# A change to a kernel

A Trainium2 kernel in raw Bass. Each change is traced through the code before it is run; then its result is given, and at the end why.

## The inputs

From the reference program:

~~~python
D_MODEL = 1024
BATCH = 1
SEQ = 256
DEPTH = 2
D_FF = 2816
CHUNK = 128
A_GROUPS = 8
A_GROUP_DIM = 128
A_WIDTH = A_GROUPS * A_GROUP_DIM
B_HEAD_DIM = 64
B_WIDTH = D_MODEL
B_HEADS = B_WIDTH // B_HEAD_DIM
DECAY_LORA = 64
AAA_LORA = 64
MV_LORA = 32
GATE_WIDTH = 2 * D_MODEL
SHIFT_WIDTH_FIRST = 3 * B_WIDTH + DECAY_LORA + AAA_LORA
SHIFT_WIDTH_REST = SHIFT_WIDTH_FIRST + MV_LORA
IN_WIDTH_FIRST = GATE_WIDTH + 2 * A_WIDTH + SHIFT_WIDTH_FIRST
IN_WIDTH_REST = GATE_WIDTH + 2 * A_WIDTH + SHIFT_WIDTH_REST
NORM_EPS = 1e-6
LN_EPS = 1e-5
GN_EPS = 64e-5
_first_inputs = first_inputs
_narrow_inputs = first_inputs
N_MIXERS = 2
HEAD_DIM = 64
FOX_HEADS = D_MODEL // HEAD_DIM
DIL_HEADS = D_MODEL // HEAD_DIM
DIL_CONFIGS = ((128, 1), (512, 4), (2048, 16))
N_DIL_GROUPS = len(DIL_CONFIGS)
ROPE_THETA = 500000.0
ROPE_DIM = HEAD_DIM // 4
Q_BLOCK = 128
EPS = 1e-6
MACARON_WEIGHT = 0.5
N_SUBLAYERS = 3
N_FOX_LAYERS = (DEPTH + 1) // 2
N_DIL_LAYERS = DEPTH // 2
def setup_inputs(seed=0):
    out = dict(first_inputs(seed))
    for name, value in second_inputs(seed + 1).items():
        if name != "x":
            out[name + "_2"] = value
    return out
def setup_inputs(seed=0):
    import zlib
    import numpy as np
    out = dict(_drawn_inputs(seed))
    spreads = {}
    factors = {'mod_b_2': 8.0,
     'norm_g_2': 8.0,
     'fox_b_f_2': 2.909,
     'fox_q_g_2': 8.0,
     'fox_k_g_2': 8.0,
     'dil_q_g_2': 8.0,
     'dil_k_g_2': 8.0}
    for name, (base, spread) in spreads.items():
        noise = np.random.default_rng([zlib.crc32(name.encode()), seed]).standard_normal(out[name].shape)
        drawn = base * np.exp(spread * noise) if base else spread * noise
        out[name] = __import__('jax').numpy.asarray(drawn.astype(out[name].dtype))
    for name, factor in factors.items():
        out[name] = (out[name] * factor).astype(out[name].dtype)
    return out
~~~

## The kernel

This version passes the check below. Parts that the changes do not touch are left out, as marked.

~~~python
import numpy as np
import concourse.bass as bass
from concourse import mybir
F32 = mybir.dt.float32
F32R = mybir.dt.float32r
I32 = mybir.dt.int32
I8 = mybir.dt.int8
ALU = mybir.AluOpType
ACT = mybir.ActivationFunctionType
AX = mybir.AxisListType
P = 128
T = 256
D = 1024
DT = D // P
FF = 2816
FT = FF // P
HEADS = 16
HD = 64
CH = 128
NCH = T // CH
TPU = 16
HALF = TPU // 2
DOWN_UNITS = FT * DT // TPU
FFN_UNITS = FT + DOWN_UNITS
NORM_EPS = 1e-6
LN_EPS = 1e-5
GN_EPS = 64e-5
# ... lines 28 to 34 stand in the diff
AHEAD = 3
# ... lines 36 to 38 left out
    for _name, _n in (("ffn1_norm", 8), ("mix_norm", 8), ("ffn2_norm", 8), ("ln_g", 8), ("ln_b", 8),
                      ("mu", 26), ("a0", 8), ("v0", 8), ("k_k", 8), ("k_a", 8), ("r_k", 8),
                      ("gn_g", 8), ("gn_b", 8)):
        COL[_name, _l] = _at
        _at += _n
for _name, _n in (("final_norm", 8), ("norm_g", 48), ("fox_g", 2), ("dil_g", 6), ("inv_freq", 1)):
    COL[_name] = _at
    _at += _n
# ... lines 47 to 72 stand in the diff
    ends = [(2 * FT * e - 1) // HALF + 1 if e else 0 for e in (d, d + 1)]
    return range(*ends)
class Plan:
# ... lines 76 to 78 left out
        self.emptied = {"act": 0, "dve": 0}
# ... lines 80 to 85 left out
    def use(self, key, engine, at_once=True):
        self.uses[key] = (len(self.order), engine)
        self.order.append(key)
        if at_once:
            self.fill(key)
            self.empty(key)
    def empty(self, key):
        engine = self.uses[key][1]
# ... lines 94 to 100 left out
    def load_units(self, count=1):
        for _ in range(count):
            n = sum(kind == "unit" for kind, _ in self.items)
            self.item_of["unit", n] = len(self.items)
            self.items.append(("unit", n))
    def load_mod(self):
        self.item_of["mod", self.mods] = len(self.items)
        self.items.append(("mod", self.mods))
        self.mods += 1
def make_plan():
    p = Plan()
    def ffn(i):
# ... lines 113 to 123 stand in the diff
        p.stream(("mix", l), 37)
# ... lines 125 to 144 left out
        for s in range(4):
            p.use(("bonus", l, s), "dve")
        for s in range(4):
# ... lines 148 to 156 stand in the diff
                p.use(("y", l, c), "act", at_once=False)
            if a == "y":
                p.fill(("y", l, c))
                p.empty(("y", l, c))
# ... lines 161 to 169 stand in the diff
            if b and i == GATE_STEPS[0]:
# ... lines 171 to 190 left out
    for l in range(2):
# ... lines 192 to 209 left out
        p.stream(("out", 2 + l), 4)
# ... lines 211 to 236 stand in the diff
def ffn_norm(i):
    return (0, 2, 3, 5, 7, 9, 10, 12)[i]
PLAN = make_plan()
def build_program(nc, src, out):
    sem = {}
    def signal(name):
        sem[name] = nc.alloc_semaphore(name)
        return sem[name]
    at = [nc.sbuf_base + (-nc.sbuf_base) % 64]
    def place(name, shape, dt=F32, where=None):
        size = int(np.prod(shape[1:])) * (1 if dt == I8 else 4)
        size += -size % 32
        if where is None:
            where = at[0]
            at[0] += size
        return nc.alloc_sbuf_tensor_at(name, list(shape), dt, offset=where)
# ... lines 253 to 255 left out
    h = place("h_split", [P, 2, DT, T], F32R)
    pieces_at = at[0]
# ... lines 258 to 264 stand in the diff
    gain2 = place("modulated_gain", [P, 6, DT])
    gate2 = place("residual_gate", [P, 6, DT])
# ... lines 267 to 271 left out
    def over(name, shape, kb, dt=F32):
        return place(name, shape, dt, where=arena + int(kb * KB))
# ... lines 274 to 277 left out
    k_ = over("k", [P, DT, T], 8)
    v_ = over("v", [P, DT, T], 16)
    decay = over("decay", [P, NCH, D], 24)
    a_ = over("a", [P, DT, T], 32)
    kk = over("kk", [P, DT, T], 40)
    va = over("va", [P, DT, T], 48)
    u_ = over("u", [P, DT, T], 56)
    bonus = v_first
# ... lines 286 to 294 left out
    pair = over("pair", [P, 2, 2, T], 64)
# ... lines 296 to 311 stand in the diff
    yb_hi = over("yb_hi", [P, DT, T], 8, F32R)
# ... lines 313 to 319 stand in the diff
# ... lines 320 to 338 left out
    sv = nc.alloc_psum_tensor("solve_banks", [P, 5, 512], F32)
    def c_(name):
        a, n = CONST[name]
        return const[:, a:a + n]
    ident, mean_w, head_w, tri, mask = (c_(n) for n in ("ident", "mean", "head", "tri", "mask"))
    def col(name, i=0, l=None):
# ... lines 345 to 351 stand in the diff
# ... lines 352 to 356 left out
    lin_filled = signal("lin_filled")
    emptied = {"act": signal("emptied_by_act"), "dve": signal("emptied_by_dve")}
# ... lines 359 to 372 left out
    mod_summed = signal("mod_summed")
# ... lines 374 to 386 left out
    scaled = signal("scaled")
# ... lines 388 to 399 stand in the diff
# ... lines 400 to 493 left out
    def wait_filled(eng, key):
        eng.wait_ge(lin_filled, PLAN.filled[key])
        return lin[:, PLAN.uses[key][0] % 3, :]
    def wait_emptied(eng, key):
        _, engine, count = PLAN.uses[key]
        eng.wait_ge(emptied[engine], count)
# ... lines 500 to 512 left out
        l, sub = divmod(n - 7, 3)
# ... lines 514 to 524 left out
    with nc.Block() as block:
        @block.sync
        def _(sp):
# ... lines 528 to 577 left out
# ... lines 578 to 589 stand in the diff
            next_half = [0]
            def link(ins):
                steps[0] += 1
                ins.then_inc(act_step, 1)
                act.wait_ge(act_step, steps[0])
# ... lines 595 to 605 left out
            def square(key, in_):
# ... lines 607 to 611 left out
            def root(out_, in_):
# ... lines 613 to 640 left out
            def ffn(i):
                base = FFN_AT[i]
                norm(ffn_norm(i))
                for j in range(FT):
                    keep_ahead(base + 2 * j + 1)
                    bank = wait_filled(act, ("gu", i, j))
                    n = FT * i + j
                    if n >= 3:
                        wait_emptied(act, gu_key(n - 3))
                    nc.scalar.activation(silu[:, n % 3, :], bank[:, 0:T], ACT.Silu).then_inc(silu_ready, 1)
                    if j:
                        hidden_high(i, j - 1)
                hidden_high(i, FT - 1)
                for d in range(4):
                    halves = down_halves(d)
                    keep_ahead(base + 2 * FT + halves[1])
                    early_square(("down", i), d)
                    keep_ahead(base + 2 * FT + halves[-1])
# ... lines 659 to 773 left out
            def group_norm(stage, l, s):
                w = slice(2 * s, 2 * s + 2)
                if stage == "square":
                    wait_emptied(act, ("gmean", l, s))
                    nc.scalar.activation(k_[:, w, :], r_[:, w, :], ACT.Square).then_inc(group_squared, 1)
                elif stage == "root":
                    root(k_[:, w, :], k_[:, w, :])
                elif stage == "high":
                    act.wait_ge(yb_temp, 4 * l + s + 1)
                    nc.scalar.activation(yb_hi[:, w, :], r_[:, w, :], ACT.Copy).then_inc(yb_hi_ready, 1)
# ... lines 784 to 790 stand in the diff
                    if q:
                        act.wait_ge(scaled, q)
                    nc.scalar.activation(e_pos[:], cum, ACT.Exp)
                    nc.scalar.activation(e_neg[:], cum, ACT.Exp, scale=-1.0).then_inc(emptied["act"], 1)
                elif stage == "score0":
# ... lines 796 to 807 stand in the diff
            def attention(l):
# ... lines 809 to 816 left out
                half = base
# ... lines 818 to 890 left out
        def _(dve):
# ... lines 892 to 894 left out
            def link(ins):
                steps[0] += 1
                ins.then_inc(dve_step, 1)
                dve.wait_ge(dve_step, steps[0])
# ... lines 899 to 948 left out
            def mod_dot(m, t):
                item = PLAN.item_of["mod", m]
                n = 2 * m + t
                if t == 0:
                    dve.wait_ge(raw_loaded[item % RAW_SLOTS], 16 * (item // RAW_SLOTS + 1))
                w = raw[:, item % RAW_SLOTS, t * D:(t + 1) * D]
                V.tensor_tensor_reduce(out=w, in0=w, in1=c_rows[:], scale=1.0, scalar=mod[:, n:n + 1], op0=ALU.mult,
                                       op1=ALU.add, accum_out=mod[:, n:n + 1]).then_inc(mod_summed, 1)
# ... lines 957 to 961 left out
            def ffn(i):
                base = FFN_AT[i]
                norm(ffn_norm(i))
                for j in range(FT):
                    keep_ahead(base + 2 * j + 1)
                    n = FT * i + j
                    bank = wait_filled(dve, ("gu", i, j))
                    dve.wait_ge(silu_ready, n + 1)
                    if n >= 3:
# ... lines 971 to 977 stand in the diff
                        hidden_rest(i, j - 1)
                hidden_rest(i, FT - 1)
# ... lines 980 to 986 stand in the diff
                bank = pairs(wait_filled(dve, key))
                if factor is not None:
                    V.scalar_tensor_tensor(x[:, c:c + 2, :], bank, factor, x[:, c:c + 2, :], ALU.mult, ALU.add)\
                        .then_inc(emptied["dve"], 1)
                else:
                    V.scalar_tensor_tensor(x[:, c, :], bank[:, 0, :], gate2[:, which, c:c + 1], x[:, c, :],
                                           ALU.mult, ALU.add)
                    V.scalar_tensor_tensor(x[:, c + 1, :], bank[:, 1, :], gate2[:, which, c + 1:c + 2],
                                           x[:, c + 1, :], ALU.mult, ALU.add).then_inc(emptied["dve"], 1)
            def rwkv(l):
# ... lines 997 to 1066 left out
                for s in range(4):
                    roots[0] += 1
# ... lines 1069 to 1075 stand in the diff
                    bs = bs_b[:, 2 * s * CH:(2 * s + 2) * CH].rearrange("p (g t) -> p g t", g=2)
                    bank4 = bank.rearrange("p (g j t) -> p g j t", g=2, j=NCH)
# ... lines 1078 to 1080 left out
                    ins.then_inc(emptied["dve"], 1)
# ... lines 1082 to 1087 left out
                for s in range(4):
                    n = 4 * l + s
                    if s >= 2:
                        wait_filled(dve, ("bonus", l, s - 2))
                    for c in (2 * s, 2 * s + 1):
                        ins = V.scalar_tensor_tensor(pair[:, s % 2, c % 2, :], r_[:, c, :], col("r_k", c, l),
                                                     k_[:, c, :], ALU.mult, ALU.mult)
                    ins.then_inc(rk_ready, 1)
# ... lines 1096 to 1104 stand in the diff
                gates = base + 2 * 21
                solve("cum", l, 0)
                for c, i, a, b in SOLVE:
                    if a:
                        solve(a, l, c)
                    if b:
                        solve(b, l, c + 1)
# ... lines 1112 to 1120 stand in the diff
                        solve("cum", l, c + 2)
# ... lines 1122 to 1197 left out
            def bonus_of(l, s):
                bank = wait_filled(dve, ("bonus", l, s))
                w = slice(2 * s, 2 * s + 2)
                V.tensor_tensor(bonus[:, w, :], pairs(bank), v_[:, w, :], ALU.mult).then_inc(emptied["dve"], 1)
# ... lines 1202 to 1208 stand in the diff
                    if c >= 2:
# ... lines 1210 to 1256 stand in the diff
                        w = slice(64 * hh, 64 * hh + 64)
                        ins = V.tensor_scalar(s0[w, w], b4[w, 2 * P + 64 * hh:2 * P + 64 * hh + 64],
                                              state_scale[w, b:b + 1], None, ALU.mult)
                    ins.then_inc(rec_dve, 1)
                elif stage == "rhs1":
                    dve.wait_ge(rec_pe, 5 * q + 4)
# ... lines 1263 to 1269 stand in the diff
                norm(8 + 3 * l)
# ... lines 1271 to 1288 left out
                half = base
# ... lines 1290 to 1349 left out
                for hd in range(HEADS):
                    dve.wait_ge(probs_ready, HEADS * l + hd + 1)
                    lg = logits[hd % 2]
                    st = stat[:, hd % 2, :]
# ... lines 1354 to 1366 left out
            dve.wait_ge(consts_loaded, 64)
            dve.wait_ge(c_ready, 1)
            for l in range(2):
# ... lines 1370 to 1390 stand in the diff
            def bank_for(key):
                n = PLAN.uses[key][0]
                if n >= 3:
                    wait_emptied(pe, PLAN.order[n - 3])
                return lin[:, n % 3, :]
# ... lines 1396 to 1596 left out
                    two_tiles(proj + 8 + 2 * s, ("pb", l, s), (YB, YB))
# ... lines 1598 to 1613 left out
            def group_norm(stage, l, s):
                w = slice(2 * s, 2 * s + 2)
                if stage == "mean":
                    bank = bank_for(("gmean", l, s))
                    wait_emptied(pe, ("y", l, 2 * s + 1))
                    M(bank, head_w, r_[:, w, :], start=True, stop=True).then_inc(lin_filled, 1)
                elif stage == "var":
                    bank = bank_for(("gvar", l, s))
                    pe.wait_ge(group_squared, 4 * l + s + 1)
                    M(bank, head_w, k_[:, w, :], start=True, stop=True).then_inc(lin_filled, 1)
            def solve(stage, l, c):
                q, b = DT * l + c, c % 2
# ... lines 1626 to 1632 stand in the diff
                    for j in range(NCH):
                        ins = M(bank[:, j * (CH + 1):(j + 1) * (CH + 1)], decay[:, j, c * P:(c + 1) * P], tri,
# ... lines 1635 to 1703 stand in the diff
                        M(b4[:, 3 * P + 64 * hh:3 * P + 64 * hh + 64], akt(2 * hh + 1), v_tok(1, hh),
                          start=(hh == 0), stop=False, skip_group_check=True)
                    M(b4[:, 3 * P:4 * P], ar[:, b, 1, 0:CH], s0[:], start=False, stop=True, skip_group_check=True)\
                        .then_inc(rec_pe, 1)
# ... lines 1708 to 1714 stand in the diff
                    y = lin[:, PLAN.uses["y", l, c][0] % 3, :]
                    M(y[:, CH:2 * CH], s0[:], ar[:, b, 1, CH:2 * CH], start=True, stop=False, skip_group_check=True)
                    pe.wait_ge(rec_dve, 5 * q + 5)
                    for hh in range(2):
# ... lines 1719 to 1725 stand in the diff
# ... lines 1726 to 1728 left out
                half = base
                def finish_qk(g, c):
# ... lines 1731 to 1733 left out
                    M(bank, head_w, pieces[:, p % 2, :, :], start=True, stop=True).then_inc(lin_filled, 1)
# ... lines 1735 to 1825 left out
def constants():
    i = np.arange(P)
    const = np.zeros((P, NCONST), np.float32)
    def put(name, value):
        a, n = CONST[name]
        const[:, a:a + n] = value
    put("ident", np.eye(P))
    put("mean", 1.0 / D)
    put("head", i[:, None] // HD == i[None, :] // HD)
# ... lines 1835 to 1851 stand in the diff
# ... lines 1852 to 1884 left out
    def ffn(gate, up, w_down):
        stream.extend(units(zip(tiles(gate), tiles(up))))
        stream.extend(down(w_down))
# ... lines 1888 to 1892 left out
        pa, pb = tiles(a["w_proj_a"][l]), tiles(a["w_proj_b"][l])
# ... lines 1894 to 1919 left out
    def put(key, v):
        n = v.shape[-1] // P
        cols[:, COL[key]:COL[key] + n] = column(v)
# ... lines 1923 to 1963 left out
~~~

## The check

Each version is built for the chip and then run in the instruction-level simulator with its race detector on. The run must end, and the outputs must be finite and agree with the reference within bounds. A version can fail by a data race, a semaphore race, a deadlock, NaN or inf, wrong values, a read of memory that it has not written, or a refusal by the build. The simulator fills memory that was never written with NaN and refuses most reads of bytes that still belong to an earlier tile.

## Change 1, to the kernel above

~~~diff
--- before.py
+++ after.py
@@ -28,7 +28,8 @@
 DECAY_SCALE = float(np.exp(-0.5))
 NEG = -1e30
 GROUPS = 3
-LEVELS = (2, 4, 8, 16, 32, 64)
+SUB = CH // 2
+LEVELS = (1, 2, 4, 8, 16, 32)
 MOD_UNITS = 72
 RAW_SLOTS = 3
 SPLIT_SLOTS = 4
@@ -47,26 +48,27 @@
 NCOLS = _at
 CONST = {}
 _at = 0
-for _name, _n in (("ident", P), ("mean", P), ("head", P), ("tri", 129), ("mask", 2 * P), ("neg2", P), ("neg2t", P), ("one", 1), ("norm_eps", 1), ("ln_eps", 1)):
+for _name, _n in (("ident", P), ("mean", P), ("head", P), ("tri", 129), ("mask", 2 * P), ("ident_sub", SUB), ("norm_eps", 1), ("ln_eps", 1)):
     CONST[_name] = (_at, _n)
     _at += _n
 NCONST = _at
-FIRST_HALF = ("score0", "score1", "score2", "score3", "low", "z0", "p0", "t0", "z1", "p1", "t1", "z2", "p2", "t2")
-SECOND_HALF = ("z3", "p3", "t3", "z4", "p4", "t4", "z5", "p5", "rhs0", "u0", "st", "rhs1", "u1", "y")
-CUM_STEP = 11
+FIRST_HALF = ("score0", "score1", "seed", "z0", "p0", "z1", "p1", "z2", "p2", "z3", "p3")
+SECOND_HALF = ("z4", "p4", "zlast", "plast", "rhs0", "u0", "st", "rhs1", "u1", "y", None)
+CUM_STEP = 9
 MOD_FFN = 6
+MOD_NETWORKS = 7
 MOD_SPREAD = ((0,), (1,), ())
-MOD_DOTS = {2: (0, 0), 5: (0, 1), 9: (1, 0), 11: (1, 1)}
+MOD_DOTS = {2: 0, 5: 1}
 MOD_AT = {}
-GATE_STEPS = range(5, 10)
-GATE_TAKEN = 10
-SPLIT_STEPS = (6, 7)
-GROUP_STEPS = {0: "mean", 1: "square", 3: "var", 5: "invert0", 6: "invert1", 7: "root", 8: "scale", 9: "affine",
-               10: "bonus", 11: "high", 12: "rest"}
+GATE_STEPS = range(3, 9)
+GATE_TAKEN = 9
+SPLIT_STEPS = (4, 7)
+GROUP_STEPS = ({2: "mean", 4: "square", 6: "var", 8: "invert0", 10: "invert1"},
+               {0: "root", 2: "scale", 4: "affine", 6: "bonus", 8: "high", 10: "rest"})
 SOLVE = [(c, i, SECOND_HALF[i] if c >= 0 else None, FIRST_HALF[i] if c < DT - 1 else None)
          for c in range(-1, DT) for i in range(len(FIRST_HALF))]
 def group_norm_at(c, i):
-    return (GROUP_STEPS[i], c // 2 - 1) if c >= 2 and c % 2 == 0 and i in GROUP_STEPS else (None, None)
+    return (GROUP_STEPS[c % 2][i], c // 2 - 1) if c >= 2 and i in GROUP_STEPS[c % 2] else (None, None)
 def mod_done(j):
     return (j - 4) // 3 if j >= 4 and (j - 4) % 3 == 0 and (j - 4) // 3 < MOD_FFN else None
 def down_halves(d):
@@ -113,11 +115,11 @@
         p.stream(("ffn", i), FFN_UNITS)
         for j in range(FT):
             p.use(("gu", i, j), "dve")
-            if i < 4 and mod_done(j) is not None:
+            if i < MOD_NETWORKS and mod_done(j) is not None:
                 MOD_AT["ffn", i, mod_done(j)] = len(MOD_AT)
         for d in range(DT // 2):
             p.use(("down", i, d), "dve")
-            if i < 4:
+            if i < MOD_NETWORKS:
                 MOD_AT["ffn", i, MOD_FFN + d] = len(MOD_AT)
     for l in range(2):
         ffn(2 * l)
@@ -148,9 +150,8 @@
             p.use(("vt", l, s), "act")
         p.use(("cum", l, 0), "act")
         for c, i, a, b in SOLVE:
-            if i == 0 and c >= 0:
-                for n in range(2):
-                    MOD_AT["solve", l, c, n] = len(MOD_AT)
+            if i == 0 and c == DT - 1:
+                MOD_AT["solve", l] = len(MOD_AT)
             if b and i == GATE_TAKEN:
                 p.empty(("gate", l, c + 1))
             if a == "st":
@@ -161,9 +162,8 @@
             if b == "score0":
                 p.use(("kbt", l, c + 1), "act")
             if b and b[:5] == "score":
-                p.use(("score", l, c + 1, int(b[5])), "dve")
-            elif b == "low":
-                p.use(("low", l, c + 1), "dve")
+                for hh in range(2):
+                    p.use(("score", l, c + 1, 2 * int(b[5]) + hh), "dve")
             stage, s = group_norm_at(c, i)
             if stage in ("mean", "var"):
                 p.use(("g" + stage, l, s), "dve")
@@ -211,26 +211,21 @@
         for d in range(4):
             p.use(("out", 2 + l, d), "dve")
         ffn(5 + 2 * l)
-    for l in range(2):
-        for i in (2 * l, 2 * l + 1):
-            done = 0
-            at = [3 * m + 4 for m in range(MOD_FFN)]
-            at += [FT + (down_halves(d)[0] + AHEAD) // 2 + 1 for d in range(DT // 2)]
-            for n in at:
-                p.load_units(n - done)
-                done = n
-                p.load_mod()
-            p.load_units(FFN_UNITS - done)
-            if i == 2 * l:
-                p.load_units(22)
-                for c in range(-1, DT):
-                    if c >= 0:
-                        p.load_mod()
-                    if c < DT - 1:
-                        p.load_units()
-                    if c >= 0:
-                        p.load_mod()
-                p.load_units(37 - 30 + 4)
+    for i in range(MOD_NETWORKS):
+        done = 0
+        at = [3 * m + 4 for m in range(MOD_FFN)]
+        at += [FT + (down_halves(d)[0] + AHEAD) // 2 + 1 for d in range(DT // 2)]
+        for n in at:
+            p.load_units(n - done)
+            done = n
+            p.load_mod()
+        p.load_units(FFN_UNITS - done)
+        if i in (0, 2):
+            p.load_units(21 + DT + 1)
+            p.load_mod()
+            p.load_units(37 - 21 - DT - 1 + 4)
+        elif i in (4, 6):
+            p.load_units((13, 36)[(i - 4) // 2] + 4)
     p.load_units(p.units - sum(kind == "unit" for kind, _ in p.items))
     assert p.mods == MOD_UNITS == len(MOD_AT)
     return p
@@ -258,7 +253,7 @@
     pieces = place("squares", [P, 2, 2, T])
     v_first = place("v_first", [P, DT, T])
     const = place("constants", [P, NCONST])
-    level_masks = place("level_masks", [P, 2, len(LEVELS), P], I8)
+    level_masks = place("level_masks", [P, len(LEVELS), 2, SUB], I8)
     cols = place("columns", [P, NCOLS])
     mod = place("modulation", [P, 144])
     c_rows = place("condition_rows", [P, D])
@@ -296,16 +291,15 @@
     e_pos = nc.alloc_sbuf_tensor_at("exp_pos", [P, NCH, CH + 1], F32, offset=pieces_at)
     e_neg = nc.alloc_sbuf_tensor_at("exp_neg", [P, NCH, CH + 1], F32, offset=pieces_at + 1056)
     gbk = (over("scores_0", [P, 4, 4 * CH], 64), over("scores_1", [P, 4, 4 * CH], 72))
-    t_inv = over("inverse", [P, 2, 4, CH], 80)
-    q_inv = over("inverse_t", [P, 2, 4, CH], 84)
-    z_neg = over("z_neg", [P, 2, 4, CH], 88)
+    tq = over("inverse_blocks", [P, 2, 2, 4, SUB], 80)
+    q_full = over("inverse_t", [P, 2, 4, CH], 84)
+    z_ = over("z", [P, 2, 4, SUB], 88)
     ar = over("alpha_rho", [P, 2, NCH, 2 * CH], 92)
-    beta = over("beta", [P, 2, NCH, CH], 96)
-    kappa = over("kappa", [P, 2, NCH, CH], 98)
-    kbt = over("kappa_beta_tok", [P, 2, 2, P], 100)
-    kb0 = over("kappa_beta_0", [P, 2, CH], 102)
+    beta = over("beta", [P, NCH, CH], 96)
+    kappa = over("kappa", [P, NCH, CH], 97)
+    kbt = over("kappa_beta_tok", [P, 2, 2, P], 98)
     rh = nc.alloc_sbuf_tensor_at("rhs", [P, P], F32, offset=pieces_at + 2144)
-    nu = nc.alloc_sbuf_tensor_at("neg_u", [P, P], F32, offset=pieces_at + 2656)
+    ut = nc.alloc_sbuf_tensor_at("u_tokens", [P, P], F32, offset=pieces_at + 2656)
     s0 = nc.alloc_sbuf_tensor_at("state", [P, P], F32, offset=pieces_at + 3168)
     ya_hi = over("ya_hi", [P, DT, T], 48, F32R)
     ya_lo = over("ya_lo", [P, DT, T], 56, F32R)
@@ -313,7 +307,7 @@
     yb_lo = over("yb_lo", [P, DT, T], 0, F32R)
     gate_sig = over("gate_sigmoids", [P, 2, DT, T], 32)
     merged = over("merged", [P, DT, T], 32)
-    level_floats = over("level_floats", [P, 2, len(LEVELS), P], 90)
+    level_floats = over("level_floats", [P, len(LEVELS), 2, SUB], 90)
     qk = over("qk", [P, GROUPS, 2 * DT, T], 0)
     vtok = over("v_tokens", [P, GROUPS, NCH, D], 48)
     amask = over("attention_mask", [P, GROUPS, 3 * P], 72)
@@ -345,7 +339,8 @@
         a = COL[name if l is None else (name, l)] + i
         return cols[:, a:a + 1]
     def wide(ap, n, dim=1):
-        return ap.unsqueeze(dim).to_broadcast([P, n, ap.shape[-1]])
+        shape = list(ap.shape)
+        return ap.unsqueeze(dim).to_broadcast(shape[:dim] + [n] + shape[dim:])
     consts_loaded = signal("consts_loaded")
     x_loaded = [signal(f"x_loaded_{i}") for i in range(4)]
     masks_loaded = signal("masks_loaded")
@@ -388,12 +383,11 @@
     group_squared = signal("group_squared")
     t_ready = [signal(f"t_ready_{b}") for b in range(2)]
     q_copied = [signal(f"q_copied_{b}") for b in range(2)]
-    q_started = [signal(f"q_started_{b}") for b in range(2)]
+    cleared = [signal(f"cleared_{b}") for b in range(2)]
     q_final = [signal(f"q_final_{b}") for b in range(2)]
     z_done = [signal(f"z_done_{b}") for b in range(2)]
     z_ready = [signal(f"z_ready_{b}") for b in range(2)]
     p_done = [signal(f"p_done_{b}") for b in range(2)]
-    turned = [signal(f"turned_{b}") for b in range(2)]
     rec_pe = signal("recurrence_products")
     rec_dve = signal("recurrence_kept")
     yb_temp = signal("yb_temp")
@@ -578,12 +572,22 @@
             sp.wait_ge(stored, 4 * 16)
         @block.gpsimd
         def _(pool):
+            pool.wait_ge(consts_loaded, 64)
             pool.wait_ge(masks_loaded, 16)
             nc.gpsimd.tensor_copy(level_masks[:], level_floats[:]).then_inc(masks_ready, 1)
             for l in range(2):
                 pool.wait_ge(small_loaded, 80 * (l + 1))
                 nc.gpsimd.affine_select(out=ws_t[:], in_=ws_t[:], compare_op=ALU.is_ge, fill=0.0, base=0,
                                         pattern=[[0, DT], [1, CH]], channel_multiplier=-1).then_inc(zeroed, 1)
+                for c in range(DT):
+                    b, n = c % 2, (DT * l + c) // 2
+                    if c < 2:
+                        pool.wait_ge(scaled, DT * l + 1)
+                    if n:
+                        pool.wait_ge(q_copied[b], n)
+                        pool.wait_ge(q_final[b], n)
+                    nc.gpsimd.tensor_copy(tq[:, b, :, :, :].rearrange("p h a t -> p (h a) t"),
+                                          wide(c_("ident_sub"), 8)).then_inc(cleared[b], 1)
         @block.scalar
         def _(act):
             steps = [0]
@@ -784,7 +788,7 @@
             def solve(stage, l, c):
                 q, b = DT * l + c, c % 2
                 n = q // 2
-                four = lambda i: sv[:, 2 * b + i, :].rearrange("p (a t) -> p a t", a=4)
+                z_bank = sv[:, 2 * b, 0:4 * SUB].rearrange("p (a t) -> p a t", a=4)
                 if stage == "cum":
                     bank = wait_filled(act, ("cum", l, c))
                     cum = bank[:, 0:NCH * (CH + 1)].rearrange("p (j t) -> p j t", j=NCH)
@@ -796,12 +800,18 @@
                     bank = wait_filled(act, ("kbt", l, c))
                     nc.scalar.activation(kbt[:, b, :, :], bank[:, 0:2 * P].rearrange("p (a t) -> p a t", a=2),
                                          ACT.Copy).then_inc(emptied["act"], 1)
+                elif stage == "zlast":
+                    act.wait_ge(z_done[b], 6 * n + 6)
+                    nc.scalar.activation(z_[0:SUB, b, :, :], z_bank[0:SUB], ACT.Copy).then_inc(z_ready[b], 1)
+                    act.wait_ge(t_ready[b], 6 * n + 6)
+                    for sub in range(2):
+                        w = slice(SUB * (1 - sub), SUB * (2 - sub))
+                        ins = nc.scalar.activation(q_full[w, b, :, SUB * sub:SUB * (sub + 1)], tq[w, b, 1, :, :],
+                                                   ACT.Copy)
+                    ins.then_inc(q_copied[b], 1)
                 elif stage[0] == "z":
                     act.wait_ge(z_done[b], 6 * n + int(stage[1]) + 1)
-                    nc.scalar.activation(z_neg[:, b, :, :], four(0), ACT.Copy, scale=-1.0).then_inc(z_ready[b], 1)
-                elif stage[0] == "t":
-                    act.wait_ge(turned[b], 5 * n + int(stage[1]) + 1)
-                    nc.scalar.activation(q_inv[:, b, :, :], four(0), ACT.Copy).then_inc(q_copied[b], 1)
+                    nc.scalar.activation(z_[:, b, :, :], z_bank, ACT.Copy).then_inc(z_ready[b], 1)
                 elif stage == "y":
                     bank = wait_filled(act, ("y", l, c))
                     nc.scalar.activation(r_[:, c, :], bank[:, 0:T], ACT.Copy).then_inc(emptied["act"], 1)
@@ -971,7 +981,7 @@
                         dve.wait_ge(hidden_ready, n - 2)
                     V.tensor_tensor(product[:, n % 3, :], silu[:, n % 3, :], bank[:, T:2 * T], ALU.mult)\
                         .then_inc(emptied["dve"], 1)
-                    if i < 4 and 0 < j <= 3 * MOD_FFN:
+                    if i < MOD_NETWORKS and 0 < j <= 3 * MOD_FFN:
                         for t in MOD_SPREAD[(j - 1) % 3]:
                             mod_dot(MOD_AT["ffn", i, (j - 1) // 3], t)
                     if j:
@@ -980,7 +990,7 @@
                 for d in range(4):
                     for n, w in enumerate(down_halves(d)):
                         keep_ahead(base + 2 * FT + w)
-                        if i < 4 and n < 2:
+                        if i < MOD_NETWORKS and n < 2:
                             mod_dot(MOD_AT["ffn", i, MOD_FFN + d], n)
                     residual(("down", i, d), 2 * d, 0.5 if i < 4 else None, (i - 4) // 2 * 3 + (i - 4) % 2 * 2)
             def residual(key, c, factor, which):
@@ -1069,7 +1079,7 @@
                     root_wait()
                     w = slice(2 * s, 2 * s + 2)
                     link(V.tensor_tensor(kk[:, w, :], kk[:, w, :], bonus[:, w, :], ALU.mult))
-                    link(V.tensor_tensor(a_[:, w, :], kk[:, w, :], a_[:, w, :], ALU.mult))
+                    link(V.scalar_tensor_tensor(a_[:, w, :], kk[:, w, :], -1.0, a_[:, w, :], ALU.mult, ALU.mult))
                 for s in range(4):
                     bank = wait_filled(dve, ("sgu", l, s))
                     w = slice(2 * s, 2 * s + 2)
@@ -1096,9 +1106,7 @@
                     if s:
                         bonus_of(l, s - 1)
                 bonus_of(l, 3)
-                for b in (beta, kappa):
-                    V.memset(b[0:64, 1, :, :], 0.0)
-                    V.memset(b[64:128, 0, :, :], 0.0)
+                V.memset(q_full[0:SUB, :, :, 0:SUB], 0.0)
                 link(V.memset(s0[:], 0.0))
                 if l == 0:
                     dve.wait_ge(masks_ready, 1)
@@ -1112,9 +1120,8 @@
                     stage, s = group_norm_at(c, i)
                     if stage:
                         group_norm(stage, l, s)
-                    if a and i in MOD_DOTS:
-                        which, t = MOD_DOTS[i]
-                        mod_dot(MOD_AT["solve", l, c, which], t)
+                    if c == DT - 1 and i in MOD_DOTS:
+                        mod_dot(MOD_AT["solve", l], MOD_DOTS[i])
                     if b and i in SPLIT_STEPS:
                         keep_ahead(gates + 2 * (c + 1) + 1, 1 + SPLIT_STEPS.index(i))
                     if i == len(SECOND_HALF) - 1 and c + 2 < DT:
@@ -1202,7 +1209,7 @@
             def solve(stage, l, c):
                 q, b = DT * l + c, c % 2
                 n = q // 2
-                four = lambda i: sv[:, 2 * b + i, :].rearrange("p (a t) -> p a t", a=4)
+                p_bank = sv[:, 2 * b + 1, :]
                 b4 = sv[:, 4, :]
                 if stage == "cum":
                     wait_emptied(dve, ("cum", l, c))
@@ -1210,47 +1217,39 @@
                         wait_filled(dve, ("y", l, c - 2))
                     in_chunks = lambda t: t[:, c, :].rearrange("p (j t) -> p j t", j=NCH)
                     neg_incl = e_neg[:, :, 1:CH + 1]
-                    V.tensor_tensor(ar[:, b, :, 0:CH], in_chunks(kk), e_pos[:, :, 0:CH], ALU.mult)
+                    for sub in range(2):
+                        t = slice(SUB * sub, SUB * (sub + 1))
+                        V.tensor_tensor(ar[:, b, :, SUB * (1 - sub):SUB * (2 - sub)], in_chunks(kk)[:, :, t],
+                                        e_pos[:, :, t], ALU.mult)
                     V.tensor_tensor(ar[:, b, :, CH:2 * CH], in_chunks(r_), e_pos[:, :, 1:CH + 1], ALU.mult)
                     for o, t in ((kappa, k_), (beta, a_)):
-                        for hh in range(2):
-                            w = slice(64 * hh, 64 * hh + 64)
-                            V.tensor_tensor(o[w, hh, :, :], in_chunks(t)[w], neg_incl[w], ALU.mult)
-                    for i, t in enumerate((k_, a_)):
-                        V.tensor_tensor(kb0[:, i, :], t[:, c, 0:CH], e_neg[:, 0, 1:CH + 1], ALU.mult)
+                        V.tensor_tensor(o[:], in_chunks(t), neg_incl, ALU.mult)
                     V.tensor_tensor(state_scale[:, b:b + 1], e_pos[:, 0, CH:CH + 1], e_neg[:, 1, 0:1], ALU.mult)\
                         .then_inc(scaled, 1)
                 elif stage[:5] == "score":
-                    i = int(stage[5])
-                    bank = wait_filled(dve, ("score", l, c, i))
-                    V.tensor_tensor(gbk[b][:, i, :].rearrange("p (a t) -> p a t", a=2),
-                                    bank.rearrange("p (a t) -> p a t", a=2), wide(mask, 2), ALU.mult)\
-                        .then_inc(emptied["dve"], 1)
-                elif stage == "low":
-                    bank = wait_filled(dve, ("low", l, c))
-                    V.tensor_tensor(t_inv[:, b, :, :], bank.rearrange("p (a t) -> p a t", a=4),
-                                    wide(c_("neg2"), 4), ALU.mult).then_inc(emptied["dve"], 1)
-                    wait_emptied(dve, ("low", l, c))
-                    V.tensor_tensor(t_inv[:, b, :, :], t_inv[:, b, :, :], wide(ident, 4), ALU.add)\
-                        .then_inc(t_ready[b], 1)
-                    link(V.tensor_tensor(q_inv[:, b, :, :], gbk[b][:, :, 0:CH], wide(c_("neg2t"), 4), ALU.mult))
-                    V.tensor_tensor(q_inv[:, b, :, :], q_inv[:, b, :, :], wide(ident, 4), ALU.add)\
-                        .then_inc(q_started[b], 1)
-                elif stage[0] == "p":
-                    s = int(stage[1])
-                    dve.wait_ge(p_done[b], 6 * n + s + 1)
-                    if s < 5:
-                        V.copy_predicated(t_inv[:, b, :, :], wide(level_masks[:, 0, s, :], 4), four(1))\
-                            .then_inc(t_ready[b], 1)
-                    else:
-                        V.copy_predicated(q_inv[:, b, :, :], wide(level_masks[:, 1, s, :], 4), four(1))\
-                            .then_inc(q_final[b], 1)
+                    j = int(stage[5])
+                    for hh in range(2):
+                        bank = wait_filled(dve, ("score", l, c, 2 * j + hh))
+                        V.tensor_tensor(gbk[b][:, 2 * hh + j, :].rearrange("p (a t) -> p a t", a=2),
+                                        bank.rearrange("p (a t) -> p a t", a=2), wide(mask, 2), ALU.mult)\
+                            .then_inc(emptied["dve"], 1)
+                elif stage == "plast":
+                    dve.wait_ge(p_done[b], 7 * n + 7)
+                    V.tensor_copy(q_full[SUB:CH, b, :, SUB:CH],
+                                  p_bank[SUB:CH, 0:4 * SUB].rearrange("p (a t) -> p a t", a=4)).then_inc(q_final[b], 1)
+                elif stage == "seed" or stage[0] == "p":
+                    s = 0 if stage == "seed" else int(stage[1]) + 1
+                    if s == 0:
+                        dve.wait_ge(cleared[b], n + 1)
+                    dve.wait_ge(p_done[b], 7 * n + s + 1)
+                    V.copy_predicated(tq[:, b, :, :, :], wide(level_masks[:, s, :, :], 4, 2),
+                                      p_bank.rearrange("p (h a t) -> p h a t", h=2, a=4)).then_inc(t_ready[b], 1)
                 elif stage == "rhs0":
                     dve.wait_ge(rec_pe, 5 * q + 1)
                     V.tensor_copy(rh[:], b4[:, 0:P]).then_inc(rec_dve, 1)
                 elif stage == "u0":
                     dve.wait_ge(rec_pe, 5 * q + 2)
-                    V.tensor_scalar(nu[:], b4[:, P:2 * P], -1.0, None, ALU.mult).then_inc(rec_dve, 1)
+                    V.tensor_copy(ut[:], b4[:, P:2 * P]).then_inc(rec_dve, 1)
                 elif stage == "st":
                     dve.wait_ge(rec_pe, 5 * q + 3)
                     for hh in range(2):
@@ -1263,7 +1262,7 @@
                     V.tensor_copy(rh[:], b4[:, 3 * P:4 * P]).then_inc(rec_dve, 1)
                 elif stage == "u1":
                     dve.wait_ge(rec_pe, 5 * q + 5)
-                    V.tensor_scalar(nu[:], b4[:, 0:P], -1.0, None, ALU.mult).then_inc(rec_dve, 1)
+                    V.tensor_copy(ut[:], b4[:, 0:P]).then_inc(rec_dve, 1)
             def attention(l):
                 base = MIX_AT[2 + l]
                 ng = (1, 3)[l]
@@ -1370,21 +1369,26 @@
                 ffn(2 * l)
                 rwkv(l)
                 ffn(2 * l + 1)
-            dve.wait_ge(mod_summed, 2 * MOD_UNITS)
-            for l in range(2):
-                for sub in range(3):
-                    w = 3 * l + sub
-                    a = 72 * l + 24 * sub
+            def modulate(*subs):
+                for w in subs:
+                    a = 24 * w
                     g = COL["norm_g"] + 8 * w
+                    dve.wait_ge(mod_summed, a + 24)
                     link(V.tensor_scalar(gain2[:, w, :], mod[:, a + 8:a + 16], 1.0, None, ALU.add))
                     link(V.tensor_tensor(gain2[:, w, :], gain2[:, w, :], cols[:, g:g + 8], ALU.mult))
-                    link(V.tensor_scalar(gate2[:, w, :], mod[:, a + 16:a + 24], 1.0 if sub == 1 else 0.5, None,
+                    link(V.tensor_scalar(gate2[:, w, :], mod[:, a + 16:a + 24], 1.0 if w % 3 == 1 else 0.5, None,
                                          ALU.mult))
+            modulate(0, 1, 2)
             norm(6)
-            for l in range(2):
-                ffn(4 + 2 * l)
-                attention(l)
-                ffn(5 + 2 * l)
+            ffn(4)
+            attention(0)
+            modulate(3)
+            ffn(5)
+            modulate(4)
+            ffn(6)
+            modulate(5)
+            attention(1)
+            ffn(7)
         @block.tensor
         def _(pe):
             M = nc.tensor.matmul
@@ -1626,7 +1630,9 @@
                 n = q // 2
                 zb, pb, b4 = sv[:, 2 * b, :], sv[:, 2 * b + 1, :], sv[:, 4, :]
                 part = lambda i: slice(i * CH, (i + 1) * CH)
-                lt, rbt, akt, rkt = (lambda i, a=a: gbk[b][:, i, part(a)] for a in range(4))
+                rbt, akt, rkt = (lambda i, a=a: gbk[b][:, i, part(a)] for a in (1, 2, 3))
+                half = lambda i: slice(SUB * i, SUB * (i + 1))
+                blocks = [(i, sub) for i in range(4) for sub in range(2)]
                 v_tok = lambda j, hh: v_[:, c, j * CH + 64 * hh:j * CH + 64 * hh + 64]
                 if stage == "cum":
                     bank = bank_for(("cum", l, c))
@@ -1635,69 +1641,80 @@
                                 start=True, stop=True)
                     ins.then_inc(lin_filled, 1)
                 elif stage[:5] == "score":
-                    i = int(stage[5])
-                    hh, j = i // 2, i % 2
-                    if i == 0:
+                    j = int(stage[5])
+                    if j == 0:
                         pe.wait_ge(scaled, q + 1)
                         bank = bank_for(("kbt", l, c))
-                        for a in range(2):
-                            ins = nc.tensor.transpose(bank[:, part(a)], kb0[:, a, :], ident)
+                        for a, t in enumerate((kappa, beta)):
+                            ins = nc.tensor.transpose(bank[:, part(a)], t[:, 0, :], ident)
                         ins.then_inc(lin_filled, 1)
-                    bank = bank_for(("score", l, c, i))
-                    M(bank[:, 0:2 * CH], beta[:, hh, j, :], ar[:, b, j, :], start=True, stop=True)
-                    M(bank[:, 2 * CH:4 * CH], kappa[:, hh, j, :], ar[:, b, j, :], start=True, stop=True)\
-                        .then_inc(lin_filled, 1)
-                elif stage == "low":
-                    bank = bank_for(("low", l, c))
+                    banks = [bank_for(("score", l, c, 2 * j + hh)) for hh in range(2)]
+                    for a, t in enumerate((beta, kappa)):
+                        for hh in range(2):
+                            w = half(hh)
+                            ins = M(banks[hh][:, 2 * a * CH:2 * (a + 1) * CH], t[w, j, :], ar[w, b, j, :],
+                                    start=True, stop=True)
+                            if a:
+                                ins.then_inc(lin_filled, 1)
+                elif stage == "seed":
+                    if n:
+                        pe.wait_ge(q_final[b], n)
+                    for j in range(NCH):
+                        for sub in range(2):
+                            for hh in range(2):
+                                w, i = half(hh), 2 * hh + j
+                                al, be = ar[w, b, j, half(1 - sub)], beta[w, j, half(sub)]
+                                M(pb[half(sub), half(i)], al, be, start=True, stop=True)
+                                ins = M(pb[half(1 - sub), half(4 + i)], be, al, start=True, stop=True)
+                    ins.then_inc(p_done[b], 1)
+                elif stage == "zlast":
+                    pe.wait_ge(t_ready[b], 6 * n + 6)
+                    w = half(0)
                     for i in range(4):
-                        ins = M(bank[:, part(i)], ar[:, b, i % 2, 0:CH], beta[:, i // 2, i % 2, :],
+                        ins = M(zb[w, half(i)], gbk[b][w, i, half(0)], tq[w, b, 0, i, :], start=True, stop=True)
+                    ins.then_inc(z_done[b], 1)
+                elif stage == "plast":
+                    pe.wait_ge(z_ready[b], 6 * n + 6)
+                    w = half(0)
+                    for i in range(4):
+                        ins = M(pb[half(1), half(i)], z_[w, b, i, :], tq[w, b, 1, i, :], start=True, stop=True)
+                    ins.then_inc(p_done[b], 1)
+                elif stage[0] == "z":
+                    pe.wait_ge(t_ready[b], 6 * n + int(stage[1]) + 1)
+                    for i, sub in blocks:
+                        w = half(sub)
+                        ins = M(zb[half(1 - sub), half(i)], gbk[b][w, i, half(1 - sub)], tq[w, b, 0, i, :],
                                 start=True, stop=True)
-                    ins.then_inc(lin_filled, 1)
-                elif stage[0] == "z":
-                    s = int(stage[1])
-                    pe.wait_ge(t_ready[b], 6 * n + s + 1)
-                    if s:
-                        pe.wait_ge(q_copied[b], 5 * n + s)
-                    for i in range(4):
-                        ins = M(zb[:, part(i)], lt(i), t_inv[:, b, i, :], start=True, stop=True)
                     ins.then_inc(z_done[b], 1)
                 elif stage[0] == "p":
-                    s = int(stage[1])
-                    if s == 0:
-                        pe.wait_ge(q_started[b], n + 1)
-                    pe.wait_ge(z_ready[b], 6 * n + s + 1)
-                    for i in range(4):
-                        if s < 5:
-                            ins = M(pb[:, part(i)], q_inv[:, b, i, :], z_neg[:, b, i, :], start=True, stop=True)
-                        else:
-                            ins = M(pb[:, part(i)], z_neg[:, b, i, :], q_inv[:, b, i, :], start=True, stop=True)
+                    pe.wait_ge(z_ready[b], 6 * n + int(stage[1]) + 1)
+                    for i, sub in blocks:
+                        w = half(1 - sub)
+                        z, qt = z_[w, b, i, :], tq[w, b, 1, i, :]
+                        M(pb[half(sub), half(i)], qt, z, start=True, stop=True)
+                        ins = M(pb[w, half(4 + i)], z, qt, start=True, stop=True)
                     ins.then_inc(p_done[b], 1)
-                elif stage[0] == "t":
-                    s = int(stage[1])
-                    pe.wait_ge(t_ready[b], 6 * n + s + 2)
-                    for i in range(4):
-                        ins = nc.tensor.transpose(zb[:, part(i)], t_inv[:, b, i, :], ident)
-                    ins.then_inc(turned[b], 1)
                 elif stage == "rhs0":
-                    pe.wait_ge(q_final[b], n + 1)
                     for hh in range(2):
                         ins = M(b4[:, 64 * hh:64 * hh + 64], akt(2 * hh), v_tok(0, hh), start=True, stop=True)
                     ins.then_inc(rec_pe, 1)
                 elif stage == "u0":
                     pe.wait_ge(rec_dve, 5 * q + 1)
+                    pe.wait_ge(q_copied[b], n + 1)
+                    pe.wait_ge(q_final[b], n + 1)
                     for hh in range(2):
-                        ins = M(b4[:, P + 64 * hh:P + 64 * hh + 64], q_inv[:, b, 2 * hh, :],
+                        ins = M(b4[:, P + 64 * hh:P + 64 * hh + 64], q_full[:, b, 2 * hh, :],
                                 rh[:, 64 * hh:64 * hh + 64], start=True, stop=True)
                     ins.then_inc(rec_pe, 1)
                 elif stage == "st":
                     pe.wait_ge(rec_dve, 5 * q + 2)
                     M(b4[:, 2 * P:3 * P], kbt[:, b, 0, :], v_[:, c, 0:P], start=True, stop=False)
-                    M(b4[:, 2 * P:3 * P], kbt[:, b, 1, :], nu[:], start=False, stop=True).then_inc(rec_pe, 1)
+                    M(b4[:, 2 * P:3 * P], kbt[:, b, 1, :], ut[:], start=False, stop=True).then_inc(rec_pe, 1)
                     y = bank_for(("y", l, c))
                     for hh in range(2):
                         w = slice(64 * hh, 64 * hh + 64)
                         M(y[w, 0:CH], v_tok(0, hh), rkt(2 * hh), start=True, stop=False)
-                        M(y[w, 0:CH], nu[:, w], rbt(2 * hh), start=False, stop=True)
+                        M(y[w, 0:CH], ut[:, w], rbt(2 * hh), start=False, stop=True)
                 elif stage == "rhs1":
                     pe.wait_ge(rec_dve, 5 * q + 3)
                     for hh in range(2):
@@ -1708,7 +1725,7 @@
                 elif stage == "u1":
                     pe.wait_ge(rec_dve, 5 * q + 4)
                     for hh in range(2):
-                        ins = M(b4[:, 64 * hh:64 * hh + 64], q_inv[:, b, 2 * hh + 1, :], rh[:, 64 * hh:64 * hh + 64],
+                        ins = M(b4[:, 64 * hh:64 * hh + 64], q_full[:, b, 2 * hh + 1, :], rh[:, 64 * hh:64 * hh + 64],
                                 start=True, stop=True)
                     ins.then_inc(rec_pe, 1)
                 elif stage == "y":
@@ -1719,7 +1736,7 @@
                         w = slice(64 * hh, 64 * hh + 64)
                         M(y[w, CH:2 * CH], v_tok(1, hh), rkt(2 * hh + 1), start=False, stop=False,
                           skip_group_check=True)
-                        ins = M(y[w, CH:2 * CH], nu[:, w], rbt(2 * hh + 1), start=False, stop=(hh == 1),
+                        ins = M(y[w, CH:2 * CH], ut[:, w], rbt(2 * hh + 1), start=False, stop=(hh == 1),
                                 skip_group_check=True)
                     ins.then_inc(lin_filled, 1)
             def attention(l):
@@ -1835,17 +1852,17 @@
     mid = CH // 2 - 1
     put("tri", -DECAY_SCALE * ((i[:, None] <= np.arange(CH + 1)[None, :] - 1).astype(np.float64)
                                - (i[:, None] <= mid)))
-    put("mask", np.concatenate([i[:, None] < i[None, :], i[:, None] <= i[None, :]], 1))
-    below = (i[:, None] % 2 == 1) & (i[None, :] == i[:, None] - 1)
-    put("neg2", -1.0 * below)
-    put("neg2t", -1.0 * below.T)
-    put("one", 1.0)
+    swapped = (i + SUB) % CH
+    put("mask", np.concatenate([i[:, None] < swapped[None, :], i[:, None] <= i[None, :]], 1))
+    put("ident_sub", i[:, None] % SUB == i[None, :SUB])
     put("norm_eps", NORM_EPS)
     put("ln_eps", LN_EPS)
-    levels = np.zeros((P, 2, len(LEVELS), P), np.float32)
+    levels = np.zeros((2, SUB, len(LEVELS), 2, SUB), np.float32)
+    e = np.arange(SUB)
     for s, m in enumerate(LEVELS):
-        b = (i[:, None] // m % 2 == 1) & (i[None, :] // m == i[:, None] // m - 1)
-        levels[:, 0, s], levels[:, 1, s] = b, b.T
+        b = (e[:, None] // m % 2 == 1) & (e[None, :] // m == e[:, None] // m - 1)
+        levels[:, :, s, 0], levels[:, :, s, 1] = b, b.T
+    levels = levels.reshape(P, len(LEVELS), 2, SUB)
     rope = np.zeros((P, P), np.float32)
     for base in (0, HD):
         for f in range(8):
~~~

### Trace

1. Hunks in order.
- Constants: `SUB`=64, `LEVELS` 1..32, one `ident_sub` column block, new `FIRST_HALF`/`SECOND_HALF` (11 entries each), step tables, `MOD_NETWORKS`=7.
- Plan: modulation keys, four `score` keys in pairs, no `low`, new load order.
- SBUF: `level_masks`, `tq`, `q_full`, `z_`, single `beta`/`kappa`, `kbt`, `ut`, `level_floats`; `wide` builds its shape from `ap.shape`.
- Semaphores: `cleared` added; `q_started`, `turned` removed.
- Pool resets `tq`. ACT: `z`, `zlast`. DVE: negated `a_`, memset of `q_full`, `cum`, scores, `seed`, `p`, `plast`, `ut`, `modulate`. PE: scores, seed, z, p, zlast, plast, recurrence waits.
- Host: swapped mask, levels.

2. Space, in KiB of the arena. `tq` 2·2·4·64·4 = 4 (80-84), `q_full` 4 (84-88), `z_` 2 (88-90), `ar` 4 (92-96), `beta` 1 (96-97), `kappa` 1 (97-98), `kbt` 2 (98-100). None overlap. `level_floats` is 3 (90-93) and overlaps `ar`. The Pool copies it first, and DVE has `dve.wait_ge(masks_ready, 1)` before the first `cum` writes `ar`. Closed.

3. Is the swapped layout consistent? Alpha of half sub sits at position 1-sub. `swapped = (i + SUB) % CH` makes mask column p stand for token p+64 mod 128, the same rule. `rh` from `akt` therefore has tokens 0..63 on partitions 64..127. `q_full[w, ..., SUB*sub:...]` with w = half(1-sub) puts T0 transposed at partitions 64..127, columns 0..63, and T1 transposed at 0..63, columns 64..127. The memset zeroes 0..63 × 0..63, which is late input to early output. `plast` fills the remaining quarter. All four quarters have a writer.

4. Algebra of the stages. `seed` puts N = alpha·beta on half(sub), h=0, and its transpose on half(1-sub), h=1; level m=1 picks the subdiagonal over the identity. `z` gives N·T on half(1-sub), from `gbk[w, i, half(1-sub)]` and `tq[w, b, 0]`, both on half(sub). `p` has `z` and `qt` both on half(1-sub), giving T·N·T on half(sub) and its transpose on half(1-sub). Levels 2..32 follow with p0..p4. `zlast` uses beta tokens 0..63 and alpha tokens 64..127 (position half(0)); `plast` gives (T1·N21·T0) transposed on half(1). Beta is negated in `a_`, so N = -L, and `ut` replaces `nu` in state and y. Signs agree.

5. Semaphore counts per use n of slot b. `t_ready`: seed plus p0..p4 = 6; `z4` waits 6n+5, `zlast` 6n+6. `z_done` and `z_ready`: z0..z4 plus zlast = 6. `p_done`: seed, p0..p4, plast = 7; DVE waits 7n+1 for seed, 7n+2 for p0 (s=1), 7n+6 for p4, 7n+7 for plast. `q_copied` and `q_final` one each; `u0` waits both at n+1. Dispatch: `zlast`/`plast` are tested before `stage[0]` in PE, ACT and DVE. The trailing `None` is skipped by `if a:` in the printed DVE loop.

6. Does the Pool reset race with readers of `tq`? For c=2, b=0, n=1 it waits `q_copied[0]` ≥ 1 (ACT's reads) and `q_final[0]` ≥ 1, which follows PE's `plast` product and thus all earlier PE reads. DVE's predicated copy comes before those. The next seed waits `cleared[b]` ≥ n+1. At c=0 of layer 0 only `scaled` ≥ 1 is required, and nothing printed uses 80-84 then. `ident_sub` is covered by the new `consts_loaded` wait. Layer 1, c=0: n=4, reached by layer 0's four uses. No cycle.

7. `beta` and `kappa` have no double buffer. DVE writes them for c+2 after i=10 of trip c. Their readers for c+1 are the scores at i=0,1 and seed at i=2. DVE has waited `p_done` for seed c+1 before i=10, and TensorE matmuls finish in order. On trip c=-1, `cum` 1 follows seed 0. Trip c=5 writes for 7 after seed 6. `ar[b]` is covered by the wait on `("y", l, c - 2)`.

8. `zb`, `pb`, `z_` reuse. Each next z waits a `t_ready` that follows `z_ready`, so ACT had read `zb`. Each next p waits a `z_ready` that follows `t_ready`, so DVE had read `pb`. Seed of c+2 waits `q_final[b]` ≥ n. Dropping the `q_final` wait at `rhs0` is harmless: it reads `gbk`, written before t_ready, and writes `b4[:, 0:P]`, whose last reader was awaited by `y` through `rec_dve` 5q+5.

9. `lin` slots. In even c: gmean(2), gate(3), y(6), gvar(6), cum(9). `cum` takes gate's slot, and gate is emptied at step 9 by an engine that waits for gate's fill at step 8. The two score banks taken together need keys n-3 older than both. No deadlock from printed lines; the PE and ACT solve loops are left out.

10. Modulation. Counts: 7·10 + 2 = 72. `modulate(0,1,2)` needs 72 sums; four networks plus two solve items give 84. `modulate(3)` needs 96, with 104 done; `modulate(4)` 120, with 124; `modulate(5)` 144, with 144. Solve item: 30 units go before it, as in the old order where eight followed the first 22. Closed.

11. TensorE row tiles into one bank. In `seed`, hh=0 and hh=1 contract rows 0..63 and 64..127 and both write `pb` on the same partitions; `p` does likewise. The Trainium skill's PSUM page says different row tiles in one bank × quadrant can collide on the chip. These are issued back to back with nothing between them. All are TensorE writes to disjoint columns, completing in program order; whether the simulator counts the overlap as a conflict cannot be settled from the lines. Score pairs avoid it with separate banks.

12. Operands: `copy_predicated` has three free dims with a zero-step mask dim; data comes from PSUM as one input. Partition starts are 0 or 64. No GpSimd operand is in PSUM. `q_full` is memset before hidden buffers of that range can be checked; lines left out.

13. Weighing: layout, algebra, counts and buffer reuse close. The riskiest new accesses are the row-tiled writes to `pb`, and the Pool's writes to `tq`, the latter closed by the waits on `q_copied` and `q_final`. The row-tile point is the main remaining chance of failure, as a bank conflict. The forecast is a pass.

Verdict before the run: it passes the check (chance of passing: 64 in 100).

### Result

The version failed with a data race.

~~~text
PsumBankConflict: PSUM bank conflict (core 0): PE WRITE(solve_banks) and the earlier PE WRITE(solve_banks) both use PSUM bank 4, partitions 0-31, and nothing orders them: the earlier instruction is PE instruction #2705 and engine PE is only synchronized with PE instructions through #2699. PSUM collision: two Tensor Engine matmuls from different row tiles (stationary operands at SBUF partitions 0 and 64, tiling mode 64x64) write the same PSUM bank quadrant (partitions 0-63 and 0-63) without ordering. The PE array runs different row tiles of one tiling mode concurrently; on trn2 this is NRT error 1004 (PSUM_COLLISION) at 4 or more fp32 columns per matmul and silently wrong sums at 1-2 columns.
Prior Instruction I-14607 :  PE Matmult out=[dt.float32@solve_banks_set+512:[[2560, 64], [1, 64]]] in=[dt.float32@beta_93_set:[[256, 64], [1, 64]], dt.float32@alpha_rho_92_set+64:[[1024, 64], [1, 64]]] start_tensor_calc=True stop_tensor_calc=True tile_size=(64, 64) tile_position=(0, 0) 
Current Instruction I-14609 :  PE Matmult out=[dt.float32@solve_banks_set+640:[[2560, 64], [1, 64]]] in=[dt.float32@beta_93_set+16384:[[256, 64], [1, 64]], dt.float32@alpha_rho_92_set+65600:[[1024, 64], [1, 64]]] start_tensor_calc=True stop_tensor_calc=True tile_size=(64, 64) tile_position=(64, 0) 
~~~

## Trying a fix

Step 11 found it: `pb` of slot 0 is bank 4; columns +512 (`hh` 0, row tile 0) and +640 (`hh` 1, row tile 64) share partitions 0-63. Stages `p0` to `p4` repeat the slip. An order between the row tiles is one cure.

~~~diff
--- before.py
+++ after.py
@@ -389,4 +389,5 @@
     z_ready = [signal(f"z_ready_{b}") for b in range(2)]
     p_done = [signal(f"p_done_{b}") for b in range(2)]
+    row_done = [signal(f"row_done_{b}") for b in range(2)]
     rec_pe = signal("recurrence_products")
     rec_dve = signal("recurrence_kept")
@@ -1660,7 +1661,10 @@
                     if n:
                         pe.wait_ge(q_final[b], n)
-                    for j in range(NCH):
-                        for sub in range(2):
-                            for hh in range(2):
+                    for hh in range(2):
+                        if hh:
+                            ins.then_inc(row_done[b], 1)
+                            pe.wait_ge(row_done[b], 6 * n + 1)
+                        for j in range(NCH):
+                            for sub in range(2):
                                 w, i = half(hh), 2 * hh + j
                                 al, be = ar[w, b, j, half(1 - sub)], beta[w, j, half(sub)]
@@ -1689,9 +1693,13 @@
                 elif stage[0] == "p":
                     pe.wait_ge(z_ready[b], 6 * n + int(stage[1]) + 1)
-                    for i, sub in blocks:
+                    for sub in range(2):
                         w = half(1 - sub)
-                        z, qt = z_[w, b, i, :], tq[w, b, 1, i, :]
-                        M(pb[half(sub), half(i)], qt, z, start=True, stop=True)
-                        ins = M(pb[w, half(4 + i)], z, qt, start=True, stop=True)
+                        if sub:
+                            ins.then_inc(row_done[b], 1)
+                            pe.wait_ge(row_done[b], 6 * n + int(stage[1]) + 2)
+                        for i in range(4):
+                            z, qt = z_[w, b, i, :], tq[w, b, 1, i, :]
+                            M(pb[half(sub), half(i)], qt, z, start=True, stop=True)
+                            ins = M(pb[w, half(4 + i)], z, qt, start=True, stop=True)
                     ins.then_inc(p_done[b], 1)
                 elif stage == "rhs0":
~~~

Each of `seed` and `p0` to `p4` now finishes one row tile before the other writes `pb`. `row_done` rises six times per slot use: 6n+1 at `seed`, 6n+2 to 6n+6 after. The wait follows its own increment, so it adds no cycle. The `z` stages write opposite halves from their two row tiles, and `zlast` and `plast` use one. Later faults in values, or in left-out lines, are the main remaining risk. Chance of passing: 80 in 100.

The patched version passed the check.

The run confirms that an order between the row tiles clears the conflict in `seed`. The `p` hunk was not tested alone, and the patched version was not run on a chip. This cures the fault: each PE wait holds one row tile's products until the other's have completed. It gives up the overlap of the two row tiles in `seed` and `p0` to `p4`, while the split into halves of 64 rows stays. The printed lines show no other place to mend.

## Why change 1 failed

The deciding rule, in the message and on the Trainium skill's PSUM page, is that different row tiles of one tiling mode may not write one bank × quadrant together. Disjoint columns do not help. Before the change, `beta` and `kappa` were zero-padded to full height and the `z` and `p` products took full-height blocks, so all contracted 128 rows in one row tile. A chip would be harmed: at 64 columns per product, both sources give error 1004.

The trace in hindsight. The forecast was wrong. Step 11 found the right place and the skill's rule. It then set the rule aside because the writes have "disjoint columns, completing in program order", and left the checker's view open. Neither point is an exemption. The PSUM page asks software to synchronise row tiles and records error 1004 at 4 or more fp32 columns. Completion order on TensorE does not keep concurrent row tiles out of one bank. Listing output half, bank and contracted half for the first four `seed` products would have shown the pair. Step 13 then ranked this certain clash below a pass.

Step 11's "`p` does likewise" is loose. There the row tile follows `w = half(1 - sub)`, not the head, so the clash is between the two `sub` blocks. Its remark that the score pairs use separate banks is right. The counts in steps 5 and 10 hold on recount.

To carry over. When a change cuts TensorE contractions to part of the rows, tabulate row tile against output bank and quadrant for every product. Two row tiles of one tiling mode that write one bank × quadrant, where nothing makes the later write wait for the earlier one to complete, are a fault, even with disjoint columns.
